# Forward pass of recurrent, differential-attention and gated convolutional feed-forward layers

A Trainium2 kernel in Tile, and a series of changes to it. Each change is traced through the code, then its result is given.

The kernel keeps 288 token columns as sixteen feature chunks `x[c]` in SBUF and streams every weight matrix except `w_gate` as units of at most eight 128-row blocks. For unit `i` the main loop issues `load` up to `prefetch` units ahead on the sync queue, runs `cutw` up to `ahead` units ahead to split raw weights into high and low float32r parts on ScalarE and VectorE, and then issues three matmuls per block into a `pacc` bank. When a tile's last unit is issued, its `done` callback queues epilogue stages in `Stream`, which `run_due` emits in order of due unit and sequence number, while `S.force` emits pending stages early until a named result exists. Phase pools `rgp`, `ffn0`, `attn` and `ffn1` follow one another in SBUF, each closed before the next is opened. Semaphores and slot waits are generated from the tile accesses, and the order on each engine follows the code under `tc.manual_schedule()`.

## The inputs

The reference program's inputs, by name, type and shape:

~~~text
x_prompt: float32 [1, 256, 2048]
x_sample: float32 [1, 32, 2048]
state_rglru_conv: float32 [1, 1, 3, 2048]
state_rglru_h: float32 [1, 1, 2048]
cache_attn_k: float32 [1, 1, 256, 16, 128]
cache_attn_v: float32 [1, 1, 256, 8, 256]
state_ffn_conv: float32 [2, 1, 2, 11264]
rg_norm: float32 [1, 2048]
rg_w_in: float32 [1, 2048, 4096]
rg_conv_w: float32 [1, 4, 2048]
rg_conv_b: float32 [1, 2048]
rg_gate_w: float32 [1, 16, 128, 256]
rg_gate_b: float32 [1, 16, 256]
rg_log_lambda: float32 [1, 2048]
rg_w_out: float32 [1, 2048, 2048]
at_norm: float32 [1, 2048]
at_w_qkv: float32 [1, 2048, 6144]
at_lambda: float32 [1, 4, 128]
at_subln: float32 [1, 256]
at_w_out: float32 [1, 2048, 2048]
ffn_norm: float32 [2, 2048]
ffn_w_up: float32 [2, 2048, 11264]
ffn_conv_w: float32 [2, 3, 11264]
ffn_conv_b: float32 [2, 11264]
ffn_w_down: float32 [2, 5632, 2048]
final_norm: float32 [2048]
~~~

## The kernel

This version passes the check below.

~~~python
import math
from contextlib import ExitStack
import numpy as np
import concourse.bacc as bacc
import concourse.bass as bass
import concourse.tile as tile
from concourse import bass_utils, mybir
from concourse.masks import make_identity
F32 = mybir.dt.float32
F32R = mybir.dt.float32r
I32 = mybir.dt.int32
AF = mybir.ActivationFunctionType
OP = mybir.AluOpType
AX = mybir.AxisListType
P = 128
D = 2048
NS, NP = 32, 256
T = NS + NP
KC = D // P
DFF = 5632
NF = DFF // P
HALF = NF // 2
NH = 8
EPS = 1e-6
NEG = -1e30
LAM0 = 0.8 - 0.6 * math.exp(-0.3 * 1)
SCALE = 128.0 ** -0.5
REC_W = 296
REC_N = 292
REC_P = 36
UP_W = 292
UP_N = 290
UP_P = 34
RG_COLS = {}
FF_COLS = {}
def _cols(table, parts):
    off = 0
    for name, n in parts:
        table[name] = (off, n)
        off += n
    return off
N_RG = _cols(RG_COLS, [("norm", KC), ("cw", 4 * KC), ("cb", KC), ("gb", 2 * KC), ("ll", KC),
                       ("h0", KC), ("hist", 3 * KC), ("an", KC), ("sub", 2), ("fin", KC)])
N_FF = _cols(FF_COLS, [("n0", KC), ("n1", KC)]
             + [(f"{k}{l}", n * 2 * NF) for l in range(2) for k, n in (("w", 3), ("b", 1), ("h", 2))])
class Stream:
    def __init__(self):
        self.units = []
        self.pending = []
        self.done = set()
        self.seq = 0
    def at(self, due, fn):
        self.pending.append((due, self.seq, fn))
        self.seq += 1
    def chain(self, base, *stages):
        if stages:
            lag, fn = stages[0]
            def run():
                fn()
                self.chain(base, *stages[1:])
            self.at(base + lag, run)
    def run_due(self, now):
        while True:
            ready = [e for e in self.pending if e[0] <= now]
            if not ready:
                return
            e = min(ready, key=lambda a: (a[0], a[1]))
            self.pending.remove(e)
            e[2]()
    def force(self, keys):
        while any(k not in self.done for k in keys):
            e = min(self.pending, key=lambda a: (a[0], a[1]))
            self.pending.remove(e)
            e[2]()
def trunk(ctx, tc, d, prefetch=5, ahead=3):
    nc = tc.nc
    S = Stream()
    const = ctx.enter_context(tc.tile_pool(name="const", bufs=1))
    main = ctx.enter_context(tc.tile_pool(name="main", bufs=1))
    wpool = ctx.enter_context(tc.tile_pool(name="wpool", bufs=4))
    com = ctx.enter_context(tc.tile_pool(name="com", bufs=2))
    pacc = ctx.enter_context(tc.tile_pool(name="pacc", bufs=4, space=bass.MemoryType.PSUM))
    psS = ctx.enter_context(tc.tile_pool(name="psS", bufs=1, space=bass.MemoryType.PSUM))
    psA = ctx.enter_context(tc.tile_pool(name="psA", bufs=2, space=bass.MemoryType.PSUM))
    x = [main.tile([P, T], F32, tag=f"x{c}", name=f"x{c}") for c in range(KC)]
    xh = [main.tile([P, T], F32R, tag=f"xh{c}", name=f"xh{c}") for c in range(KC)]
    xl = [main.tile([P, T], F32R, tag=f"xl{c}", name=f"xl{c}") for c in range(KC)]
    Hh = [main.tile([P, T], F32R, tag=f"Hh{c}", name=f"Hh{c}") for c in range(KC)]
    Hl = [main.tile([P, T], F32R, tag=f"Hl{c}", name=f"Hl{c}") for c in range(KC)]
    crg = const.tile([P, N_RG], F32, tag="crg", name="crg")
    cff = const.tile([P, N_FF], F32, tag="cff", name="cff")
    ones = const.tile([P, P], F32, tag="ones", name="ones")
    ident = const.tile([P, P], F32, tag="ident", name="ident")
    lam = const.tile([P, 4], F32, tag="lam", name="lam")
    spc = const.tile([P, 6, KC], F32, tag="spc", name="spc")
    subc = const.tile([P, 2], F32, tag="subc", name="subc")
    st_conv = const.tile([P, KC, 2, 3], F32, tag="st_conv", name="st_conv")
    st_h = const.tile([P, KC, 2], F32, tag="st_h", name="st_h")
    st_ff = const.tile([P, 2 * NF, 2, 2], F32, tag="st_ff", name="st_ff")
    def rg(name, i, n=1):
        o = RG_COLS[name][0] + i
        return crg[:, o:o + n]
    def ff(name, i, n=1):
        o = FF_COLS[name][0] + i
        return cff[:, o:o + n]
    def r32(t):
        return t.bitcast(F32)
    def split(hi, lo, src):
        nc.scalar.activation(hi, src, AF.Copy)
        nc.vector.tensor_sub(lo, src, r32(hi))
    def norm_hi(c, gcol):
        nc.scalar.activation(xh[c], x[c], AF.Copy, scale=gcol)
    def norm_lo(c, gcol, key):
        nc.vector.scalar_tensor_tensor(xl[c], x[c], gcol, r32(xh[c]), op0=OP.mult, op1=OP.subtract)
        S.done.add((key, c))
    acc_box = {}
    def norm_sq(c):
        sq = com.tile([P, T], F32, tag="sq", name="sq")
        nc.scalar.activation(sq, x[c], AF.Square)
        if c == 0:
            acc_box["a"] = com.tile([P, T], F32, tag="ssq", name="ssq", bufs=1)
            nc.gpsimd.tensor_copy(acc_box["a"], sq)
        else:
            nc.gpsimd.tensor_add(acc_box["a"], acc_box["a"], sq)
    def rsqrt_steps(total, n, tag, bufs):
        v = com.tile([P, T], F32, tag="nv", name="nv", bufs=1)
        z = com.tile([P, T], F32, tag="nz", name="nz", bufs=1)
        y = com.tile([P, T], F32, tag=tag, name=tag, bufs=bufs)
        def guess():
            nc.vector.tensor_scalar(v, total, 1.0 / n, EPS, op0=OP.mult, op1=OP.add)
            nc.vector.tensor_scalar(y.bitcast(I32), v.bitcast(I32), -0.5, float(0x5F3759DF),
                                    op0=OP.mult, op1=OP.add)
        def better():
            nc.vector.tensor_mul(z, y, y)
            nc.vector.scalar_tensor_tensor(z, z, -0.5, v, op0=OP.mult, op1=OP.mult)
            nc.vector.scalar_tensor_tensor(y, z, 1.5, y, op0=OP.add, op1=OP.mult)
        return y, guess, better, better, better
    def rsqrt_row(total, n, tag, bufs):
        y, *steps = rsqrt_steps(total, n, tag, bufs)
        for f in steps:
            f()
        return y
    rb_box = {}
    def norm_row(key):
        ps = psA.tile([P, 512], F32, tag="A", name="ssq_ps")
        nc.tensor.matmul(ps[:, :T], ones, acc_box["a"], start=True, stop=True)
        rb_box["r"] = rsqrt_row(ps[:, :T], D, "rb", 1)
        S.done.add((key, "r"))
    def evac_scaled(dst, ps, key):
        S.force([(key, "r")])
        nc.vector.tensor_mul(dst, ps, rb_box["r"][:, :ps.shape[-1]])
    def tile_units(src, m, k0, cuts, hi, lo, need, done):
        st = {"ps": None}
        out = []
        n = sum(cuts)
        a = 0
        for w in cuts:
            ks = list(range(a, a + w))
            out.append(dict(src=src[m, :, (k0 + a) * P:(k0 + a + w) * P], ks=ks, hi=hi, lo=lo, st=st,
                            first=a == 0, last=a + w == n, need=[need(k) for k in ks], done=done,
                            pre=None))
            a += w
        return out
    def phase(tiles, group):
        out = []
        head, rest = tiles[:group], tiles[group:]
        for i in range(max(len(t) for t in head)):
            for t in head:
                if i < len(t):
                    out.append(t[i])
        for t in rest:
            out += t
        S.units += out
        return out
    def residual_done(m, gcol, key, final):
        def done(i, ps):
            def s1():
                nc.vector.tensor_add(x[m], x[m], ps[:, :T])
                if final is None:
                    return
                if final:
                    norm_sq(m)
                    nc.scalar.activation(x[m], x[m], AF.Copy, scale=gcol)
                    S.done.add((key, m))
                    return
                norm_hi(m, gcol)
                norm_sq(m)
                S.at(i + 2, lambda: norm_lo(m, gcol, key))
            S.at(i + 1, s1)
            if final is not None and m == KC - 1:
                S.at(i + 3, lambda: norm_row(key))
        return done
    rgp_cm = tc.tile_pool(name="rgp", bufs=2)
    rgp = rgp_cm.__enter__()
    pools = {"rg": (rgp_cm, rgp)}
    recbuf = [rgp.tile([P, REC_W], F32, tag=f"rec{i}", name=f"rec{i}", bufs=1) for i in range(2)]
    lamb = rgp.tile([P, 4, P], F32, tag="lamb", name="lamb", bufs=1)
    rgs = {}
    gws = {}
    def gate_weights_load(n):
        raw = rgp.tile([P, 256], F32, tag="gwr", name="gwr")
        nc.sync.dma_start(raw, d["w_gate"][n])
        gws[n] = raw
    def gate_weights_split(n):
        hi = rgp.tile([P, 256], F32R, tag="gwh", name="gwh")
        lo = rgp.tile([P, 256], F32R, tag="gwl", name="gwl")
        split(hi, lo, gws[n])
        gws[n] = (hi, lo)
    def rec_done(n):
        def done(i, ps):
            buf = recbuf[n % 2]
            e = rgs[n] = {}
            k = n % 2
            def s1():
                gate_weights_load(n)
                nc.gpsimd.tensor_copy(buf[:, 0:3], rg("hist", 3 * n, 3))
                S.force([("n0", "r")])
                rb = rb_box["r"]
                nc.vector.tensor_mul(buf[:, 3:35], ps[:, 0:NS], rb[:, 0:NS])
                nc.vector.tensor_mul(buf[:, 39:295], ps[:, NS:T], rb[:, NS:T])
                e["xc"] = rgp.tile([P, REC_N], F32, tag="xc", name="xc", bufs=4)
                nc.scalar.activation(e["xc"], buf[:, 0:REC_N], AF.Identity,
                                     scale=rg("cw", n), bias=rg("cb", n))
                nc.gpsimd.tensor_copy(st_conv[:, n, 0, :], buf[:, 292:295])
                nc.gpsimd.tensor_copy(st_conv[:, n, 1, :], buf[:, 32:35])
            def s2():
                for t in range(1, 4):
                    nc.vector.scalar_tensor_tensor(e["xc"], buf[:, t:t + REC_N], rg("cw", t * KC + n),
                                                   e["xc"], op0=OP.mult, op1=OP.add)
            def s3():
                e["h"] = rgp.tile([P, REC_N], F32R, tag="xch", name="xch")
                nc.scalar.activation(e["h"], e["xc"], AF.Copy)
                gate_weights_split(n)
            def s4():
                e["l"] = rgp.tile([P, REC_N], F32R, tag="xcl", name="xcl")
                nc.vector.tensor_sub(e["l"], e["xc"], r32(e["h"]))
            def s6():
                gp = psS.tile([P, 2, 512], F32, tag="S", name="gate_ps")
                e["gp"] = gp
                wh, wl = gws[n]
                for j in range(2):
                    c0 = j * P
                    o = gp[:, j, :REC_N]
                    nc.tensor.matmul(o, wh[:, c0:c0 + P], e["h"], start=True, stop=False)
                    nc.tensor.matmul(o, wh[:, c0:c0 + P], e["l"], start=False, stop=False)
                    nc.tensor.matmul(o, wl[:, c0:c0 + P], e["h"], start=False, stop=True)
            def s7():
                gp = e["gp"]
                r = rgp.tile([P, REC_N], F32, tag="r", name="r", bufs=2)
                e["i"] = rgp.tile([P, REC_N], F32, tag="ip", name="ip", bufs=4)
                nc.scalar.activation(r, gp[:, 0, :REC_N], AF.Sigmoid, bias=rg("gb", 2 * n))
                nc.scalar.activation(e["i"], gp[:, 1, :REC_N], AF.Sigmoid, bias=rg("gb", 2 * n + 1))
                e["t"] = rgp.tile([P, REC_N], F32, tag="t", name="t", bufs=4)
                nc.scalar.activation(e["t"], r, AF.Tanh, scale=spc[:, 0, n:n + 1])
                e["q"] = rgp.tile([P, REC_N], F32, tag="q", name="q", bufs=2)
                nc.scalar.activation(e["q"], e["t"], AF.Copy, bias=1.0)
                nc.gpsimd.tensor_mul(e["i"], e["i"], e["xc"])
            def s8():
                nc.vector.reciprocal(e["q"], e["q"])
                nc.gpsimd.tensor_mul(e["i"], e["i"], e["q"])
            def s9():
                e["a"] = rgp.tile([P, REC_N], F32, tag="a", name="a", bufs=4)
                nc.scalar.activation(e["a"], e["q"], AF.Copy, scale=2.0, bias=-1.0)
            stages = [(1, s1), (2, s2), (3, s3), (4, s4), (6, s6), (7, s7), (8, s8), (9, s9)]
            if k == 1:
                def s10():
                    for q in (n - 1, n):
                        u = rgs[q]
                        nc.scalar.activation(u["t"], u["t"], AF.Sqrt, scale=4.0)
                        nc.gpsimd.tensor_mul(u["i"], u["i"], u["t"])
                def s11(q):
                    def f():
                        u = rgs[q]
                        u["hs"] = rgp.tile([P, T], F32, tag="hs", name="hs", bufs=4)
                        nc.vector.tensor_tensor_scan(u["hs"][:, 0:NS], u["a"][:, 0:NS], u["i"][:, 0:NS],
                                                     rg("h0", q), op0=OP.mult, op1=OP.add)
                        nc.vector.tensor_tensor_scan(u["hs"][:, NS:T], u["a"][:, REC_P:REC_N],
                                                     u["i"][:, REC_P:REC_N], 0.0,
                                                     op0=OP.mult, op1=OP.add)
                        nc.gpsimd.tensor_copy(st_h[:, q, :], u["hs"][:, NS - 1:T:NP])
                        S.done.add(("hs", q))
                    return f
                stages += [(10, s10), (11, s11(n - 1)), (12, s11(n))]
            S.chain(i, *stages)
        return done
    def gate_done(n):
        def done(i, ps):
            e = {}
            k = n % 2
            def s1():
                e["y"] = rgp.tile([P, T], F32, tag="y", name="y", bufs=4)
                evac_scaled(e["y"], ps[:, :T], "n0")
            def s2():
                nc.scalar.activation(e["y"], e["y"], AF.Gelu_apprx_tanh)
            def s3():
                S.force([("hs", n)])
                nc.gpsimd.tensor_mul(e["y"], e["y"], rgs[n]["hs"])
            def s4():
                nc.scalar.activation(Hh[n], e["y"], AF.Copy)
            def s5():
                nc.vector.tensor_sub(Hl[n], e["y"], r32(Hh[n]))
                S.done.add(("H0", n))
            w = 0 if k else 2
            S.chain(i, (1, s1), (2 + w, s2), (3 + w, s3), (4 + w, s4), (5 + w, s5))
        return done
    ffx = {}
    def up_done(l, half, j, branch, pair):
        def done(i, ps):
            f = branch * NF + half * HALF + j
            key = f"n{2 * l + 1}"
            def s1():
                buf = pair.setdefault(("buf", branch), ffx["buf"][ffx["n"] % 3])
                ffx["n"] += 1
                nc.gpsimd.tensor_copy(buf[:, 0:2], ff(f"h{l}", 2 * f, 2))
                S.force([(key, "r")])
                rb = rb_box["r"]
                nc.vector.tensor_mul(buf[:, 2:34], ps[:, 0:NS], rb[:, 0:NS])
                nc.vector.tensor_mul(buf[:, 36:292], ps[:, NS:T], rb[:, NS:T])
                c = pair[branch] = ffx["pool"].tile([P, UP_N], F32, tag=f"c{branch}", name="c")
                nc.scalar.activation(c, buf[:, 0:UP_N], AF.Identity,
                                     scale=ff(f"w{l}", f), bias=ff(f"b{l}", f))
                nc.gpsimd.tensor_copy(st_ff[:, f, 0, :], buf[:, 290:292])
                nc.gpsimd.tensor_copy(st_ff[:, f, 1, :], buf[:, 32:34])
            def s2():
                c, buf = pair[branch], pair[("buf", branch)]
                for t in range(1, 3):
                    nc.vector.scalar_tensor_tensor(c, buf[:, t:t + UP_N], ff(f"w{l}", t * 2 * NF + f), c,
                                                   op0=OP.mult, op1=OP.add)
            def s3():
                nc.scalar.activation(pair[0], pair[0], AF.Gelu_apprx_tanh)
            def s3b():
                h = pair["h"] = ffx["pool"].tile([P, T], F32, tag="h", name="h")
                g, u = pair[0], pair[1]
                nc.vector.tensor_mul(h[:, 0:NS], g[:, 0:NS], u[:, 0:NS])
                nc.vector.tensor_mul(h[:, NS:T], g[:, UP_P:UP_N], u[:, UP_P:UP_N])
                nc.scalar.activation(ffx["h"][j], h, AF.Copy)
            def s4():
                nc.vector.tensor_sub(ffx["l"][j], pair["h"], r32(ffx["h"][j]))
                S.done.add((("up", l, half), j))
            if branch == 0:
                S.chain(i, (1, s1), (2, s2), (3, s3))
            else:
                S.chain(i, (1, s1), (2, s2), (3, s3b), (4, s4))
        return done
    at = {}
    def head_cache_load(h):
        p = at["pool"]
        kr = p.tile([P, 2, NP], F32, tag="kr", name="kr", bufs=1)
        vr = p.tile([P, 2, NP], F32, tag="vr", name="vr", bufs=1)
        nc.sync.dma_start(kr, d["cache_k"][h])
        nc.sync.dma_start(vr, d["cache_v"][h])
        at[("cr", h)] = (kr, vr)
    def head_cache_split(h, nm):
        p = at["pool"]
        hi = p.tile([P, 2, NP], F32R, tag=f"c{nm}h", name="ch", bufs=1)
        lo = p.tile([P, 2, NP], F32R, tag=f"c{nm}l", name="cl", bufs=1)
        split(hi, lo, at[("cr", h)][nm == "v"])
        at[("c" + nm, h)] = (hi, lo)
    def qk_done(h, which, j):
        def done(i, ps):
            e = {}
            def s1():
                if which == "q" and j == 0:
                    head_cache_load(h)
                p = at["pool"]
                e["f"] = p.tile([P, T], F32, tag="qkf", name="qkf", bufs=3)
                evac_scaled(e["f"], ps[:, :T], "n2")
                e["h"] = p.tile([P, T], F32R, tag=f"{which}h{j}", name="qkh", bufs=1)
                nc.scalar.activation(e["h"], e["f"], AF.Copy)
            def s2():
                p = at["pool"]
                e["l"] = p.tile([P, T], F32R, tag=f"{which}l{j}", name="qkl", bufs=1)
                nc.vector.tensor_sub(e["l"], e["f"], r32(e["h"]))
                at[(which, h, j)] = (e["h"], e["l"])
                if which == "q" and j == 1:
                    head_cache_split(h, "k")
            S.chain(i, (1, s1), (2, s2))
            if which == "k":
                S.at(i + 3, lambda: nc.sync.dma_start(d["o_k"][2 * h + j], e["f"]))
                if j == 1:
                    lags = (5, 6, 8, 11, 12) if h < NH - 1 else (4, 5, 6, 8, 9)
                    S.chain(i, *[(t, lambda f=f: f(h)) for t, f in
                                 zip(lags, (scores, softmax, combine, probs_t, probs_lo))])
                    S.at(i + 3, lambda: head_cache_split(h, "v"))
        return done
    def mm3(o, a, b, start=True, stop=True):
        (ah, al), (bh, bl) = a, b
        nc.tensor.matmul(o, ah, bh, start=start, stop=False)
        nc.tensor.matmul(o, ah, bl, start=False, stop=False)
        nc.tensor.matmul(o, al, bh, start=False, stop=stop)
    def cut(pair, *sl):
        return tuple(t[sl] for t in pair)
    def scores(h):
        al = slice(None)
        sp = psS.tile([P, 2, 512], F32, tag="S", name="sc_ps")
        at[("sp", h)] = sp
        at[("ss", h)] = []
        for j in range(2):
            q, k = at[("q", h, j)], at[("k", h, j)]
            mm3(sp[:, j, 0:128], cut(q, al, slice(32, 160)), cut(k, al, slice(32, 160)))
            mm3(sp[:, j, 128:384], cut(q, al, slice(160, 288)), cut(k, al, slice(32, 288)))
            ss = psA.tile([P, 512], F32, tag="A", name="ss_ps")
            ck = cut(at[("ck", h)], al, j)
            mm3(ss[:, 0:256], cut(q, al, slice(0, 128)), ck)
            mm3(ss[:, 256:288], cut(q, al, slice(0, 128)), cut(k, al, slice(0, 32)))
            at[("ss", h)].append(ss)
        nc.vector.memset(sp[0:64, :, 64:128], NEG)
        nc.vector.memset(sp[0:64, :, 320:384], NEG)
    def softmax(h):
        p = at["pool"]
        sp, ss = at[("sp", h)], at[("ss", h)]
        mx = p.tile([P, 6], F32, tag="mx", name="mx")
        sm = p.tile([P, 6], F32, tag="sm", name="sm")
        mxs = p.tile([P, 2], F32, tag="mxs", name="mxs")
        sms = p.tile([P, 2], F32, tag="sms", name="sms")
        nc.vector.tensor_reduce(mx[:, 0:2], sp[:, :, 0:128], axis=AX.X, op=OP.max)
        nc.vector.tensor_reduce(mx[:, 2:4], sp[:, :, 128:384], axis=AX.X, op=OP.max)
        nc.vector.tensor_scalar(mx[:, 0:4], mx[:, 0:4], -SCALE, None, op0=OP.mult)
        for j in range(2):
            nc.vector.tensor_reduce(mxs[0:NS, j:j + 1], ss[j][0:NS, 0:T], axis=AX.X, op=OP.max)
        nc.vector.tensor_scalar(mxs[0:NS], mxs[0:NS], -SCALE, None, op0=OP.mult)
        pp = p.tile([P, 2, 384], F32, tag="pp", name="pp", bufs=1)
        pps = p.tile([P, 2, T], F32, tag="pps", name="pps", bufs=1)
        for b, (lo, hi) in enumerate(((0, 128), (128, 384))):
            for j in range(2):
                c = 2 * b + j
                nc.scalar.activation(pp[:, j, lo:hi], sp[:, j, lo:hi], AF.Exp, scale=SCALE,
                                     bias=mx[:, c:c + 1], accum_out=sm[:, c:c + 1])
        for j in range(2):
            nc.scalar.activation(pps[0:NS, j, :], ss[j][0:NS, 0:T], AF.Exp, scale=SCALE,
                                 bias=mxs[0:NS, j:j + 1], accum_out=sms[0:NS, j:j + 1])
        at[("p", h)] = (pp, pps, sm, sms)
    def combine(h):
        pp, pps, sm, sms = at[("p", h)]
        nc.vector.reciprocal(sm[:, 0:4], sm[:, 0:4])
        nc.vector.reciprocal(sms[0:NS], sms[0:NS])
        for c in (1, 3):
            nc.vector.tensor_scalar(sm[:, c:c + 1], sm[:, c:c + 1], lam[:, 3:4], None, op0=OP.mult)
        nc.vector.tensor_scalar(sms[0:NS, 1:2], sms[0:NS, 1:2], lam[0:NS, 3:4], None, op0=OP.mult)
        for b, (lo, hi) in enumerate(((0, 128), (128, 384))):
            nc.vector.tensor_scalar(pp[:, 0, lo:hi], pp[:, 0, lo:hi], sm[:, 2 * b:2 * b + 1], None,
                                    op0=OP.mult)
            nc.vector.scalar_tensor_tensor(pp[:, 0, lo:hi], pp[:, 1, lo:hi], sm[:, 2 * b + 1:2 * b + 2],
                                           pp[:, 0, lo:hi], op0=OP.mult, op1=OP.add)
        nc.vector.tensor_scalar(pps[0:NS, 0, :], pps[0:NS, 0, :], sms[0:NS, 0:1], None, op0=OP.mult)
        nc.vector.scalar_tensor_tensor(pps[0:NS, 0, :], pps[0:NS, 1, :], sms[0:NS, 1:2],
                                       pps[0:NS, 0, :], op0=OP.mult, op1=OP.add)
    def probs_t(h):
        p = at["pool"]
        pp, pps = at[("p", h)][:2]
        tp = psA.tile([P, 512], F32, tag="A", name="pt_ps")
        for b in range(2):
            nc.tensor.transpose(tp[:, 32 * b:32 * b + 32], pps[0:NS, 0, 128 * b:128 * b + 128],
                                ident[0:NS, 0:NS])
        for b in range(3):
            nc.tensor.transpose(tp[:, 64 + 128 * b:192 + 128 * b], pp[:, 0, 128 * b:128 * b + 128], ident)
        nc.tensor.transpose(tp[0:NS, 448:480], pps[0:NS, 0, 256:288], ident[0:NS, 0:NS])
        hi = p.tile([P, 480], F32R, tag="pth", name="pth", bufs=1)
        lo = p.tile([P, 480], F32R, tag="ptl", name="ptl", bufs=1)
        nc.scalar.activation(hi[:, 0:448], tp[:, 0:448], AF.Copy)
        nc.scalar.activation(hi[0:NS, 448:480], tp[0:NS, 448:480], AF.Copy)
        at[("pt", h)] = (hi, lo, tp)
    def probs_lo(h):
        hi, lo, tp = at[("pt", h)]
        nc.vector.tensor_sub(lo[:, 0:448], tp[:, 0:448], r32(hi)[:, 0:448])
        nc.vector.tensor_sub(lo[0:NS, 448:480], tp[0:NS, 448:480], r32(hi)[0:NS, 448:480])
        S.done.add(("pt", h))
    def v_done(h, e_):
        def done(i, ps):
            def s1():
                f = at["pool"].tile([P, T], F32, tag="vf", name="vf")
                evac_scaled(f, ps[:, :T], "n2")
                at[("vf", h, e_)] = f
            def s2():
                f = at[("vf", h, e_)]
                if e_ == 0:
                    for nm, w in (("v0", P), ("v1", P), ("vs", NS)):
                        for z in "hl":
                            at[(nm, h, z)] = at["pool"].tile([P, 256], F32R, tag=nm + z, name=nm + z, bufs=1)
                tp = psA.tile([P, 512], F32, tag="A", name="vt_ps")
                nc.tensor.transpose(tp[:, 0:128], f[:, 32:160], ident)
                nc.tensor.transpose(tp[:, 128:256], f[:, 160:288], ident)
                nc.tensor.transpose(tp[0:NS, 256:384], f[:, 0:32], ident)
                c = slice(128 * e_, 128 * e_ + 128)
                for nm, w, o in (("v0", P, 0), ("v1", P, 128), ("vs", NS, 256)):
                    hi, lo = at[(nm, h, "h")], at[(nm, h, "l")]
                    nc.scalar.activation(hi[0:w, c], tp[0:w, o:o + 128], AF.Copy)
                    nc.vector.tensor_sub(lo[0:w, c], tp[0:w, o:o + 128], r32(hi)[0:w, c])
            S.chain(i, (1, s1), ((6 - e_ if h < NH - 1 else 4 - e_), s2))
            S.at(i + 3, lambda: nc.sync.dma_start(d["o_v"][2 * h + e_], at[("vf", h, e_)]))
            if e_ == 1:
                lags = (9, 11) if h < NH - 1 else (6, 7)
                S.chain(i, (lags[0], lambda: av(h)), (lags[1], lambda: subln(h, i + lags[1])))
        return done
    def av(h):
        S.force([("pt", h)])
        p = at["pool"]
        pt = at[("pt", h)][:2]
        cv = at[("cv", h)]
        al = slice(None)
        at[("o", h)] = []
        sqs = []
        for e_ in range(2):
            c = slice(128 * e_, 128 * e_ + 128)
            o = psA.tile([P, 512], F32, tag="A", name="o_ps")
            v0 = tuple(at[("v0", h, z)][:, c] for z in "hl")
            v1 = tuple(at[("v1", h, z)][:, c] for z in "hl")
            vs = tuple(at[("vs", h, z)][0:NS, c] for z in "hl")
            mm3(o[:, 0:32], cut(cv, al, 0, c), cut(pt, al, slice(0, 32)), stop=False)
            mm3(o[:, 0:32], cut(cv, al, 1, c), cut(pt, al, slice(32, 64)), start=False, stop=False)
            mm3(o[:, 0:32], vs, cut(pt, slice(0, NS), slice(448, 480)), start=False)
            mm3(o[:, 32:160], v0, cut(pt, al, slice(64, 192)))
            mm3(o[:, 160:288], v0, cut(pt, al, slice(192, 320)), stop=False)
            mm3(o[:, 160:288], v1, cut(pt, al, slice(320, 448)), start=False)
            sq = p.tile([P, T], F32, tag="osq", name="osq")
            nc.scalar.activation(sq, o[:, :T], AF.Square)
            os_ = p.tile([P, T], F32, tag="os", name="os")
            nc.scalar.activation(os_, o[:, :T], AF.Copy, scale=subc[:, e_:e_ + 1])
            at[("o", h)].append(os_)
            sqs.append(sq)
        nc.gpsimd.tensor_add(sqs[0], sqs[0], sqs[1])
        at[("osq", h)] = sqs[0]
    def subln(h, now):
        ps = psA.tile([P, 512], F32, tag="A", name="osq_ps")
        nc.tensor.matmul(ps[:, :T], ones, at[("osq", h)], start=True, stop=True)
        r, *steps = rsqrt_steps(ps[:, :T], 256, "ro", 1)
        def out():
            for e_ in range(2):
                nc.vector.tensor_mul(at[("o", h)][e_], at[("o", h)][e_], r)
                nc.scalar.activation(Hh[2 * h + e_], at[("o", h)][e_], AF.Copy)
        def out_lo():
            for e_ in range(2):
                c = 2 * h + e_
                nc.vector.tensor_sub(Hl[c], at[("o", h)][e_], r32(Hh[c]))
                S.done.add(("H1", c))
        steps += [out, out_lo]
        steps[0]()
        lags = (1, 2, 4, 5, 6) if h < NH - 1 else (0, 0, 0, 0, 0)
        S.chain(now, *zip(lags, steps[1:]))
    def need_of(key):
        return lambda k: (key, k)
    order = [("r", 0), ("r", 1), ("g", 0), ("g", 1), ("r", 2), ("r", 3)]
    for n in range(4, KC, 2):
        order += [("r", n), ("r", n + 1), ("g", n - 2), ("g", n - 1)]
    order += [("g", KC - 2), ("g", KC - 1)]
    tiles = [tile_units(d["w_in"], n + (KC if w == "r" else 0), 0, [8, 8], xh, xl, need_of("n0"),
                        rec_done(n) if w == "r" else gate_done(n)) for w, n in order]
    phase(tiles, 4)
    def open_pool(name, old):
        def f():
            if old:
                cm = pools.pop(old)[0]
                cm.__exit__(None, None, None)
            cm = tc.tile_pool(name=name, bufs=2)
            pools[name] = (cm, cm.__enter__())
        return f
    phase([tile_units(d["w_rg_out"], m, 0, [8, 8], Hh, Hl, need_of("H0"),
                           residual_done(m, ff("n0", m), "n1", False)) for m in range(KC)], 4)
    def ffn(l, nkey_next, gnext, final, old):
        name = f"ffn{l}"
        def begin():
            open_pool(name, old)()
            p = pools[name][1]
            ffx["pool"] = p
            ffx["n"] = 0
            ffx["h"] = Hh + [p.tile([P, T], F32R, tag=f"Hh{c}", name="Hhx", bufs=1) for c in range(KC, HALF)]
            ffx["l"] = Hl + [p.tile([P, T], F32R, tag=f"Hl{c}", name="Hlx", bufs=1) for c in range(KC, HALF)]
            ffx["buf"] = [p.tile([P, UP_W], F32, tag=f"up{c}", name=f"up{c}", bufs=1) for c in range(3)]
            for b in ffx["buf"]:
                nc.gpsimd.memset(b[:, 34:36], 0.0)
        for half in range(2):
            tiles = []
            for j in range(HALF):
                pair = {}
                for br in range(2):
                    m = br * NF + half * HALF + j
                    tiles.append(tile_units(d[f"w_up{l}"], m, 0, [8, 8], xh, xl, need_of(f"n{2 * l + 1}"),
                                            up_done(l, half, j, br, pair)))
            us = phase(tiles, 4 if half == 0 else 1)
            if half == 0:
                us[0]["pre"] = begin
            hi, lo = LazyList(ffx, "h"), LazyList(ffx, "l")
            phase([tile_units(d[f"w_dn{l}"], m, half * HALF, [8, 7, 7], hi, lo, need_of(("up", l, half)),
                              residual_done(m, gnext(m), nkey_next, None if half == 0 else final))
                   for m in range(KC)], 4)
    class LazyList:
        def __init__(self, box, key):
            self.box, self.key = box, key
        def __getitem__(self, i):
            return self.box[self.key][i]
    ffn(0, "n2", lambda m: rg("an", m), False, "rg")
    def attn_begin():
        nc.scalar.dma_start(d["o_ffn0"], st_ff.rearrange("p f s r -> p (f s r)"))
        open_pool("attn", "ffn0")()
        at["pool"] = pools["attn"][1]
    tiles = []
    for h in range(NH):
        for w, base in (("q", 0), ("k", KC)):
            for j in range(2):
                tiles.append(tile_units(d["w_qkv"], base + 2 * h + j, 0, [8, 8], xh, xl, need_of("n2"),
                                        qk_done(h, w, j)))
        for e_ in range(2):
            tiles.append(tile_units(d["w_qkv"], 2 * KC + 2 * h + e_, 0, [8, 8], xh, xl, need_of("n2"),
                                    v_done(h, e_)))
    ua = phase(tiles, 4)
    ua[0]["pre"] = attn_begin
    phase([tile_units(d["w_at_out"], m, 0, [8, 6, 2] if m < 4 else [8, 8], Hh, Hl, need_of("H1"),
                      residual_done(m, ff("n1", m), "n3", False)) for m in range(KC)], 4)
    ffn(1, "n4", lambda m: rg("fin", m), True, "attn")
    units = S.units
    def load(u):
        u["raw"] = wpool.tile([P, 1024], F32, tag="wr", name="wr", bufs=4)
        n = len(u["ks"]) * P
        nc.sync.dma_start(u["raw"][:, :n], u["src"])
    def cutw(u):
        n = len(u["ks"]) * P
        u["wh"] = wpool.tile([P, 1024], F32R, tag="wh", name="wh")
        u["wl"] = wpool.tile([P, 1024], F32R, tag="wl", name="wl")
        split(u["wh"][:, :n], u["wl"][:, :n], u["raw"][:, :n])
    nc.vector.memset(ones, 1.0)
    for b in recbuf:
        nc.gpsimd.memset(b, 0.0)
    nc.sync.dma_start(crg, d["p_rg"])
    nc.sync.dma_start(x[0], d["x"][0])
    load(units[0])
    for c in range(1, 8):
        nc.sync.dma_start(x[c], d["x"][c])
    load(units[1])
    for c in range(8, KC):
        nc.sync.dma_start(x[c], d["x"][c])
    load(units[2])
    nc.scalar.dma_start(lamb, d["p_lam"].partition_broadcast(P))
    nc.scalar.dma_start(cff, d["p_ff"])
    make_identity(nc, ident)
    cutw(units[0])
    for c in range(8):
        norm_hi(c, rg("norm", c))
        norm_lo(c, rg("norm", c), "n0")
    cutw(units[1])
    def late_x():
        for c in range(KC):
            if c >= 8:
                norm_hi(c, rg("norm", c))
                norm_lo(c, rg("norm", c), "n0")
        for c in range(KC):
            norm_sq(c)
    def coef():
        l = rg("ll", 0, KC)
        o, e, s, s2, q, _ = (spc[:, i, :] for i in range(6))
        nc.scalar.activation(e, l, AF.Abs)
        nc.scalar.activation(e, e, AF.Exp, scale=-1.0)
        nc.vector.tensor_scalar(s, e, 2.0, None, op0=OP.add)
        nc.vector.reciprocal(s, s)
        nc.vector.tensor_mul(s, s, e)
        nc.vector.tensor_mul(s2, s, s)
        nc.vector.memset(q, 1.0 / 17)
        for k in range(7, -1, -1):
            nc.vector.tensor_mul(q, q, s2)
            nc.vector.tensor_scalar(q, q, 1.0 / (2 * k + 1), None, op0=OP.add)
        nc.vector.tensor_mul(q, q, s)
        nc.vector.tensor_scalar(o, l, -1.0, 0.0, op0=OP.mult, op1=OP.max)
        nc.vector.scalar_tensor_tensor(o, q, 2.0, o, op0=OP.mult, op1=OP.add)
        nc.vector.tensor_scalar(o, o, 4.0, None, op0=OP.mult)
    def lam_setup():
        pr = lamb[:, 0:4:2, :]
        nc.vector.tensor_mul(pr, lamb[:, 0:4:2, :], lamb[:, 1:4:2, :])
        nc.vector.tensor_reduce(lam[:, 0:2], pr, axis=AX.X, op=OP.add)
        nc.scalar.activation(lam[:, 0:2], lam[:, 0:2], AF.Exp)
        nc.vector.tensor_sub(lam[:, 2:3], lam[:, 1:2], lam[:, 0:1])
        nc.vector.tensor_scalar(lam[:, 3:4], lam[:, 2:3], -LAM0, None, op0=OP.add)
        nc.vector.tensor_scalar(subc, rg("sub", 0, 2), 1.0 - LAM0, None, op0=OP.mult)
    S.at(1, late_x)
    S.at(3, lambda: norm_row("n0"))
    S.at(4, coef)
    S.at(4, lam_setup)
    rg_end = 64 + 14
    def rg_states():
        nc.scalar.dma_start(d["o_conv"], st_conv.rearrange("p c s r -> p (c s r)"))
        nc.scalar.dma_start(d["o_h"], st_h.rearrange("p c s -> p (c s)"))
    S.at(rg_end, rg_states)
    dma_ptr, cut_ptr = 3, 2
    for i, u in enumerate(units):
        while dma_ptr < len(units) and dma_ptr <= i + prefetch:
            load(units[dma_ptr])
            dma_ptr += 1
        while cut_ptr < len(units) and cut_ptr <= i + ahead:
            cutw(units[cut_ptr])
            cut_ptr += 1
        S.run_due(i)
        if u["pre"]:
            u["pre"]()
        S.force(u["need"])
        if u["first"]:
            u["st"]["ps"] = pacc.tile([P, 512], F32, tag="acc", name="acc")
        ps = u["st"]["ps"]
        nk = len(u["ks"])
        for z, k in enumerate(u["ks"]):
            o = ps[:, :T]
            wh, wl = u["wh"][:, z * P:(z + 1) * P], u["wl"][:, z * P:(z + 1) * P]
            h, lo = u["hi"][k], u["lo"][k]
            nc.tensor.matmul(o, wh, h, start=u["first"] and z == 0, stop=False)
            nc.tensor.matmul(o, wh, lo, start=False, stop=False)
            nc.tensor.matmul(o, wl, h, start=False, stop=u["last"] and z == nk - 1)
        if u["last"]:
            u["done"](i, ps)
    S.run_due(10 ** 9)
    rb = rb_box["r"]
    for c in range(KC):
        eng = nc.gpsimd if c % 3 == 2 else nc.vector
        eng.tensor_mul(x[c], x[c], rb)
        nc.sync.dma_start(d["y"][c], x[c])
    nc.scalar.dma_start(d["o_ffn1"], st_ff.rearrange("p f s r -> p (f s r)"))
    for cm, _ in list(pools.values())[::-1]:
        cm.__exit__(None, None, None)
def build(arrays, outs):
    nc = bacc.Bacc("TRN2", target_bir_lowering=False, num_devices=1)
    d = {}
    for k, a in arrays.items():
        d[k] = nc.dram_tensor(k, a.shape, mybir.dt.from_np(a.dtype), kind="ExternalInput").ap()
    for k, s in outs.items():
        d[k] = nc.dram_tensor(k, s, F32, kind="ExternalOutput").ap()
    with tile.TileContext(nc) as tc, ExitStack() as ctx:
        with tc.manual_schedule():
            trunk(ctx, tc, d)
    nc.finalize()
    return nc
def vec(a):
    a = a.reshape(-1, a.shape[-1] // P, P)
    return a.transpose(2, 0, 1).reshape(P, -1)
def rows(a):
    a = a.reshape(a.shape[0], -1, P)
    return a.transpose(2, 1, 0).reshape(P, -1)
def weight(a):
    k, m = a.shape
    return np.ascontiguousarray(
        a.reshape(k // P, P, m // P, P).transpose(2, 1, 0, 3)).reshape(m // P, P, k)
def kernel(x_prompt, x_sample, state_rglru_conv, state_rglru_h, cache_attn_k, cache_attn_v,
           state_ffn_conv, rg_norm, rg_w_in, rg_conv_w, rg_conv_b, rg_gate_w, rg_gate_b,
           rg_log_lambda, rg_w_out, at_norm, at_w_qkv, at_lambda, at_subln, at_w_out,
           ffn_norm, ffn_w_up, ffn_conv_w, ffn_conv_b, ffn_w_down, final_norm):
    g = {k: np.asarray(v) for k, v in locals().items()}
    a = {}
    xt = np.concatenate([g["x_sample"][0], g["x_prompt"][0]], axis=0)
    a["x"] = np.ascontiguousarray(xt.T).reshape(KC, P, T)
    a["p_rg"] = np.ascontiguousarray(np.concatenate([
        vec(g["rg_norm"]), vec(g["rg_conv_w"][0]), vec(g["rg_conv_b"]),
        rows(g["rg_gate_b"][0].reshape(KC, 2, P).transpose(1, 0, 2).reshape(2, D)),
        vec(g["rg_log_lambda"]), vec(g["state_rglru_h"][0]), rows(g["state_rglru_conv"][0, 0]),
        vec(g["at_norm"]), vec(g["at_subln"]), vec(g["final_norm"][None])], axis=1))
    parts = [vec(g["ffn_norm"][0:1]), vec(g["ffn_norm"][1:2])]
    for l in range(2):
        parts += [vec(g["ffn_conv_w"][l]), vec(g["ffn_conv_b"][l:l + 1]), rows(g["state_ffn_conv"][l, 0])]
    a["p_ff"] = np.ascontiguousarray(np.concatenate(parts, axis=1))
    a["p_lam"] = np.ascontiguousarray(g["at_lambda"][0])
    a["w_gate"] = np.ascontiguousarray(g["rg_gate_w"][0])
    a["w_in"] = weight(g["rg_w_in"][0])
    a["w_rg_out"] = weight(g["rg_w_out"][0])
    a["w_qkv"] = weight(g["at_w_qkv"][0])
    a["w_at_out"] = weight(g["at_w_out"][0])
    for l in range(2):
        a[f"w_up{l}"] = weight(g["ffn_w_up"][l])
        a[f"w_dn{l}"] = weight(g["ffn_w_down"][l])
    a["cache_k"] = np.ascontiguousarray(
        g["cache_attn_k"][0, 0].reshape(NP, NH, 2, P).transpose(1, 3, 2, 0))
    a["cache_v"] = np.ascontiguousarray(
        g["cache_attn_v"][0, 0].reshape(2, P, NH, 256).transpose(2, 1, 0, 3))
    outs = {"y": (KC, P, T), "o_conv": (P, KC * 6), "o_h": (P, KC * 2), "o_k": (2 * NH, P, T),
            "o_v": (2 * NH, P, T), "o_ffn0": (P, 8 * NF), "o_ffn1": (P, 8 * NF)}
    nc = build(a, outs)
    res = bass_utils.run_bass_kernel_spmd(nc, [a], core_ids=[0]).results[0]
    r = {k: np.asarray(res[k]) for k in outs}
    y = r["y"].reshape(D, T).T
    conv = r["o_conv"].reshape(P, KC, 2, 3).transpose(2, 3, 1, 0).reshape(2, 1, 1, 3, D)
    hst = r["o_h"].reshape(P, KC, 2).transpose(2, 1, 0).reshape(2, 1, 1, D)
    k = r["o_k"].reshape(D, T).T
    v = r["o_v"].reshape(D, T).T
    fc = np.stack([r[f"o_ffn{l}"].reshape(P, 2 * NF, 2, 2).transpose(2, 3, 1, 0).reshape(2, 2, 2 * DFF)
                   for l in range(2)])
    c = np.ascontiguousarray
    return (c(y[NS:][None]), c(y[:NS][None]),
            c(conv[0]), c(hst[1]), c(k[NS:].reshape(1, 1, NP, 2 * NH, P)),
            c(v[NS:].reshape(1, 1, NP, NH, 256)), c(fc[:, 0][:, None]),
            c(conv[1]), c(hst[0]), c(k[:NS].reshape(1, 1, NS, 2 * NH, P)),
            c(v[:NS].reshape(1, 1, NS, NH, 256)), c(fc[:, 1][:, None]))
~~~

## The check

Each version is built for the chip and then run in the instruction-level simulator with its race detector on. The run must end, and the outputs must be finite and agree with the reference within bounds. A version can fail by a data race (a PSUM bank conflict among them), a semaphore race, a deadlock, NaN or inf, wrong values, a read of memory that it has not written, or a refusal by the build. The simulator fills memory that was never written with NaN and refuses most reads of bytes that still belong to an earlier tile. Tile gives a tile its slot at its first write; tiles of one tag take their slots in the order in which the code first writes them, while other ready work may be reordered; a deadlock over slots is found when the kernel is built.

## Change 1, to the kernel above

~~~diff
--- before.py
+++ after.py
@@ -218,7 +218,7 @@
                 rb = rb_box["r"]
                 nc.vector.tensor_mul(buf[:, 3:35], ps[:, 0:NS], rb[:, 0:NS])
                 nc.vector.tensor_mul(buf[:, 39:295], ps[:, NS:T], rb[:, NS:T])
-                e["xc"] = rgp.tile([P, REC_N], F32, tag="xc", name="xc", bufs=4)
+                e["xc"] = rgp.tile([P, REC_N], F32, tag="xc", name="xc", bufs=3)
                 nc.scalar.activation(e["xc"], buf[:, 0:REC_N], AF.Identity,
                                      scale=rg("cw", n), bias=rg("cb", n))
                 nc.gpsimd.tensor_copy(st_conv[:, n, 0, :], buf[:, 292:295])
~~~

The change lowers the slot count of the tag `xc` in `rgp` from four to three. Two things are to be checked: whether the `s7` read of one `xc` tile is emitted before `s1` first writes the third `xc` tile after it, and whether every `S.force` call, such as that in `gate_done`, keeps each `xc` tile's release ahead of the write that reuses its slot.

The recurrent tiles 0 to 5 finish at units 4, 5, 9, 11, 13 and 15, and later ones at 21, 23, 29, 31 and on in steps of 8. `s1` writes `xc` at lag 1. Its last reader, `nc.gpsimd.tensor_mul(e["i"], e["i"], e["xc"])` in `s7`, has lag 7. The read against the third later write is due 11 against 12, 12 against 14, 16 against 16, 18 against 22, 20 against 24, 22 against 30, then 28 against 32 and 30 against 38, repeating. Only tile 2 against tile 5 ties.

`S.force` pops the smallest `(due, seq)`. Gate tile 1 runs its `s3` at unit 10 and forces `("hs", 1)`, due 17. That emits tile 2's `s1` and then its `s7`, so the tie is settled six units early. Tile 3 ends at unit 11 and has no pending stage yet, so no fourth `xc` is written.

The forces at unit 22 reach due 23, and the only `xc` first write that they can emit is tile 6's `s1`, after tile 3's read due 18. Later gate tiles find their `hs` already emitted, or, at unit 66, no recurrent tile is left to write `xc`. Every reused slot has its last read emitted ahead of the new write.

Verdict: it passes the check.

Result: the version passed the check.

## Change 2, on top of change 1

~~~diff
--- before.py
+++ after.py
@@ -212,7 +212,6 @@
             e = rgs[n] = {}
             k = n % 2
             def s1():
-                gate_weights_load(n)
                 nc.gpsimd.tensor_copy(buf[:, 0:3], rg("hist", 3 * n, 3))
                 S.force([("n0", "r")])
                 rb = rb_box["r"]
@@ -539,12 +538,15 @@
         S.chain(now, *zip(lags, steps[1:]))
     def need_of(key):
         return lambda k: (key, k)
-    order = [("r", 0), ("r", 1), ("g", 0), ("g", 1), ("r", 2), ("r", 3)]
-    for n in range(4, KC, 2):
-        order += [("r", n), ("r", n + 1), ("g", n - 2), ("g", n - 1)]
-    order += [("g", KC - 2), ("g", KC - 1)]
-    tiles = [tile_units(d["w_in"], n + (KC if w == "r" else 0), 0, [8, 8], xh, xl, need_of("n0"),
-                        rec_done(n) if w == "r" else gate_done(n)) for w, n in order]
+    tiles = []
+    for g in range(KC // 2 + 1):
+        for n in (2 * g, 2 * g + 1):
+            if n < KC:
+                tiles.append(tile_units(d["w_in"], KC + n, 0, [8, 8], xh, xl, need_of("n0"), rec_done(n)))
+                tiles[-1][1]["load"] = (lambda n=n: gate_weights_load(n))
+        for n in (2 * g - 2, 2 * g - 1):
+            if n >= 0:
+                tiles.append(tile_units(d["w_in"], n, 0, [8, 8], xh, xl, need_of("n0"), gate_done(n)))
     phase(tiles, 4)
     def open_pool(name, old):
         def f():
@@ -612,6 +614,8 @@
         u["raw"] = wpool.tile([P, 1024], F32, tag="wr", name="wr", bufs=4)
         n = len(u["ks"]) * P
         nc.sync.dma_start(u["raw"][:, :n], u["src"])
+        if u.get("load"):
+            u["load"]()
     def cutw(u):
         n = len(u["ks"]) * P
         u["wh"] = wpool.tile([P, 1024], F32R, tag="wh", name="wh")
~~~

The change rewrites the `w_in` tile order as a loop and moves `gate_weights_load(n)` from `s1` into `load`, on the tile's second unit. Two things are to be checked: whether each `gwr` slot can be freed by `gate_weights_split` without waiting on a `wr` load queued behind the next `gwr` load, and whether each `gws[n]` holds its raw tile when `gate_weights_split(n)` runs.

The loop puts recurrent tiles 0 to 3 first, so `phase(tiles, 4)` places their second units at 4 to 7, each with a `load` entry. With `prefetch=5`, iteration 0 loads units 3, 4 and 5 and fills both `gwr` slots with `n` 0 and 1. Iteration 1 loads unit 6 and issues the third `gwr` load. The two slots are released by the splits in `s3`, due 7 and 8.

The sync queue carries unit 7's `wr` load, from iteration 2, behind that `gwr` load; the Trainium skill's DMA page puts waits at the issuing sequencer before dispatch. `cutw(units[7])`, iteration 4, reads that `wr` on ScalarE, a strict FIFO, and `gate_weights_split(0)` follows it there in iteration 7. The `gwr` load waits for the split, the split for the cut, the cut for `wr`, and `wr` for the `gwr` load: two slots held, none freed.

Each `gws[n]` is set before its split is emitted. The three `xc` slots also overfill, tile 3's `s1` being due 8 and tile 0's `s7` 11, but iteration 1 blocks first.

Verdict: it deadlocks.

Result: the version deadlocked.

~~~text
DeadlockException: Deadlock detected!
Tile gwr_275 (needed by I-276, InstDMACopy from kernel.py::202) is waiting for a slot of tag 'gwr' (without tag= or offset=, a tile's tag is its name) of pool 'rgp' (bufs=2); all of that tag's slots are held by gwr_234, gwr_238.
If the tiles on a line above must be live at the same time, raise bufs= for their tag or give some of them another tag.
  line 773, in kernel: nc = build(a, outs)
  line 726, in build: with tile.TileContext(nc) as tc, ExitStack() as ctx:
~~~

## Change 3, to the kernel above

~~~diff
--- before.py
+++ after.py
@@ -72,12 +72,12 @@
             e = min(self.pending, key=lambda a: (a[0], a[1]))
             self.pending.remove(e)
             e[2]()
-def trunk(ctx, tc, d, prefetch=5, ahead=3):
+def trunk(ctx, tc, d, prefetch=3, ahead=2):
     nc = tc.nc
     S = Stream()
     const = ctx.enter_context(tc.tile_pool(name="const", bufs=1))
     main = ctx.enter_context(tc.tile_pool(name="main", bufs=1))
-    wpool = ctx.enter_context(tc.tile_pool(name="wpool", bufs=4))
+    wpool = ctx.enter_context(tc.tile_pool(name="wpool", bufs=3))
     com = ctx.enter_context(tc.tile_pool(name="com", bufs=2))
     pacc = ctx.enter_context(tc.tile_pool(name="pacc", bufs=4, space=bass.MemoryType.PSUM))
     psS = ctx.enter_context(tc.tile_pool(name="psS", bufs=1, space=bass.MemoryType.PSUM))
~~~

The change lowers `prefetch` to three, `ahead` to two and the default slot count of `wpool` to three, leaving `wr` at four. Two things are to be checked: whether `cutw` of unit `i + 2` finds `wh` and `wl` slots whose last matmuls are already emitted, and whether `load` of unit `i + 3` finds a `wr` slot whose `split` is already emitted.

`wh` and `wl` now rotate through three slots. Units 0 and 1 are cut in the preamble, and iteration `i` cuts unit `i + 2`, so iteration 0 fills the third slot. From iteration 1 on, the cut of unit `i + 2` takes the slot of unit `i - 1`. The last readers of that slot are the matmuls on `wh` and `wl` at the end of iteration `i - 1`, emitted before iteration `i` starts. Unit `i` itself was cut in iteration `i - 2` or the preamble, so its matmuls read written weights.

`wr` keeps `bufs=4`. Units 0 to 2 are loaded in the preamble and iteration 0 loads unit 3 into the fourth slot. Later, the load of unit `i + 3` takes the slot of unit `i - 1`. Its readers are the two instructions of `split`, the ScalarE copy and the VectorE subtraction, emitted in iteration `i - 3` or the preamble.

Both slot waits therefore point at instructions already emitted, and no circle forms. `wpool` shrinks from 48 to 40 KiB per partition, so every pool still fits.

Verdict: it passes the check.

Result: the version passed the check.
